# A change to a kernel

A Trainium2 kernel in raw Bass. Each change is traced through the code before it is run; then its result is given, and at the end why.

## The inputs

From the reference program:

~~~python
D_MODEL = 1024
BATCH = 1
SEQ = 512
DEPTH = 2
N_EVEN = (DEPTH + 1) // 2
N_ODD = DEPTH // 2
RMS_EPS = 1e-6
D_FF = 2816
MAX_POS_OFFSET = 1024
GLA_HEADS = 4
GLA_DK = 128
GLA_DV = 256
GLA_QK = GLA_HEADS * GLA_DK
GLA_V = GLA_HEADS * GLA_DV
GLA_GATE_RANK = 16
GLA_GATE_NORMALIZER = 16.0
GLA_CHUNK = 64
SSM_HEADS = 16
SSM_HEADDIM = 64
SSM_DINNER = SSM_HEADS * SSM_HEADDIM
SSM_GROUPS = 4
SSM_DSTATE = 128
SSM_CONV = 4
SSM_CHUNK = 64
SSM_CONV_DIM = SSM_DINNER + 2 * SSM_GROUPS * SSM_DSTATE
AB_SPLITS = (GLA_QK, GLA_QK, GLA_V, GLA_V, GLA_GATE_RANK, SSM_DINNER, SSM_CONV_DIM, SSM_HEADS)
AB_IN = sum(AB_SPLITS)
AB_CAT = GLA_V + SSM_DINNER
MLA_HEADS = 8
MLA_Q_RANK = 384
MLA_KV_RANK = 256
MLA_NOPE = 128
MLA_ROPE = 64
MLA_V = 128
MLA_QK = MLA_NOPE + MLA_ROPE
MLA_DOWN = MLA_Q_RANK + MLA_KV_RANK + MLA_ROPE
ROPE_THETA = 10000.0
ATTN_BLOCK = 128
kernel_name = "hybrid_gla_ssd_mla_macaron"
~~~

The reference program's inputs, by name, type and shape:

~~~text
x: float32 [1, 512, 1024]
positions: int32 [1, 512]
ffn1_pre_norm: float32 [2, 1024]
ffn1_w_gate: float32 [2, 1024, 2816]
ffn1_w_up: float32 [2, 1024, 2816]
ffn1_w_down: float32 [2, 2816, 1024]
ffn1_post_norm: float32 [2, 1024]
mix_pre_norm: float32 [2, 1024]
mix_post_norm: float32 [2, 1024]
ffn2_pre_norm: float32 [2, 1024]
ffn2_w_gate: float32 [2, 1024, 2816]
ffn2_w_up: float32 [2, 1024, 2816]
ffn2_w_down: float32 [2, 2816, 1024]
ffn2_post_norm: float32 [2, 1024]
ab_w_in: float32 [1, 1024, 6176]
gla_w_gate2: float32 [1, 16, 512]
gla_b_gate2: float32 [1, 512]
gla_norm: float32 [1, 256]
ssm_conv_w: float32 [1, 4, 2048]
ssm_conv_b: float32 [1, 2048]
ssm_dt_bias: float32 [1, 16]
ssm_a_log: float32 [1, 16]
ssm_d: float32 [1, 16]
ssm_norm: float32 [1, 1024]
ab_w_out: float32 [1, 2048, 1024]
mla_w_down: float32 [1, 1024, 704]
mla_q_norm: float32 [1, 384]
mla_w_uq: float32 [1, 384, 1536]
mla_kv_norm: float32 [1, 256]
mla_w_ukv: float32 [1, 256, 2048]
mla_w_o: float32 [1, 1024, 1024]
~~~

## The kernel

This version passes the check below. Parts that the changes do not touch are left out, as marked.

~~~python
from contextlib import ExitStack
import numpy as np
import concourse.bass as bass
from concourse import mybir
F32 = mybir.dt.float32
F32R = mybir.dt.float32r
I32 = mybir.dt.int32
U8 = mybir.dt.uint8
ALU = mybir.AluOpType
ACT = mybir.ActivationFunctionType
AX_X = mybir.AxisListType.X
ds = bass.ds
P = 128
T = 512
NC = T // P
D = 1024
DK = D // P
F = 2816
FT = F // P
EPS = 1e-6
N_FFN = 4
N_SUB = 6
EVEN, ODD = 1, 4
GH, GDV = 4, 256
RANK = 16
SPANS = (64, 32, 16, 8, 4, 2, 1)
SH, SV, SG = 16, 64, 4
# ... lines 28 to 34 stand in the diff
FIRST = ("gate_up0", "qk_small", "gate_up1", "gate_up2", "latent", "gate_up3")
LAST = ("down0", "even_out", "down1", "down2", "odd_out", "down3")
SCORE_SCALE = (P + ROPE) ** -0.5
PAIRS = FT // 2
GROUPS = (PAIRS + 1) // 2
HALF_T = T // 2
def plan_down():
    order = []
    for m in range(GROUPS):
        order += [(name, m) for name in (("M1", "M6", "M5") if m == GROUPS - 1 else ("M6", "M5", "M1"))]
    for m in range(GROUPS - 2):
        order += [("M7", m), ("M3", m)]
    order += [(name, m) for name in ("M7", "M3") for m in (GROUPS - 2, GROUPS - 1)]
    return order + [("M4", m) for m in range(GROUPS)] + [("M2", m) for m in range(GROUPS)]
DOWN = plan_down()
DOWN_AT = {item: n for n, item in enumerate(DOWN)}
WEIGHT_ROW = {"M1": 0, "M3": 2, "M2": 3}
SUM_ROW = {"M5": 0, "M7": 1, "M6": 2, "M4": 3}
UNIT = {"M1": 0, "M5": 1, "M6": 2, "M4": 0, "M2": 1, "M7": 2, "M3": 3}
BANK = {"M1": 6, "M2": 6, "M6": 2, "M7": 2, "M4": 2, "M5": 4, "M3": 4}
PHASE_A = 3 * GROUPS
# ... lines 56 to 65 stand in the diff
TURN = (TURN_1, TURN_2, 2 * np.pi - TURN_1 - TURN_2)
PI_BELOW = float(np.nextafter(np.float32(np.pi), np.float32(0)))
def plan_stages():
    ffn = [[(f"gate_up{f}", 2 * FT), (f"down{f}", len(DOWN))] for f in range(N_FFN)]
    groups = [stage for g in range(SG) for stage in ((f"xbc{g}", 4), (f"z{g}", 2))]
    even = [("qk_small", 2 * GH + 1), ("vg", 16)] + groups + [("even_out", 16)]
    odd = [("latent", 6), ("up", 9), ("odd_out", 8)]
    stages, first = {}, 0
    for name, slots in ffn[0] + even + ffn[1] + ffn[2] + odd + ffn[3]:
        stages[name] = (first, slots)
        first += slots
    return stages, first
def plan_ring(stages, total):
    inner = set()
    for name in ["qk_small", "vg", "latent", "up"] + [name for g in range(SG) for name in (f"xbc{g}", f"z{g}")]:
        inner |= set(range(stages[name][0], sum(stages[name])))
    for name, count in (("even_out", 6), ("odd_out", 4)):
        inner |= set(range(stages[name][0], stages[name][0] + count))
    user, buffer, before = [None] * RING, [], []
# ... lines 85 to 95 left out
    at = {}
# ... lines 97 to 126 left out
def build_trunk(nc, dram, sums, spilled, out):
    stages, total_slots = plan_stages()
    buffer_of, slot_before = plan_ring(stages, total_slots)
    norms = plan_norms()
    first_slot = [stages[name][0] for name in FIRST] + [total_slots]
    last_slot = [stages[name][0] for name in LAST]
    half_slots = [stages[name][1] // 2 for name in LAST]
    tail_slot = [last_slot[s] + 2 * half_slots[s] - TAIL for s in range(N_SUB)]
    with ExitStack() as ctx:
        def sb(name, shape, dt=F32):
            return ctx.enter_context(nc.sbuf_tensor(name, shape, dt))
        def sem(name):
            return ctx.enter_context(nc.semaphore(name))
# ... lines 140 to 142 left out
        ident = sb("ident", [P, P])
        ones = sb("ones", [P, P])
        stats = sb("stats", [P, 8, N_SUB + 1, NC])
        x = sb("x", [P, NC, D])
        raw = [sb(f"raw{r}", [P, D]) for r in range(RAW)]
        w_hi = [sb(f"w_hi{r}", [P, D], F32R) for r in range(INNER)]
        w_lo = [sb(f"w_lo{r}", [P, D], F32R) for r in range(INNER)]
        temps, = parts(("temps", 8, T, F32))
        for r in range(INNER, RING):
            w_hi.append(sb(f"w_hi{r}", [P, D], F32R))
            w_lo.append(sb(f"w_lo{r}", [P, D], F32R))
        scaled = [temps[:, b, :] for b in range(2)]
        other = [temps[:, 2 + b, :] for b in range(2)]
        square_sum = temps[:, 4, :]
        diag = other[1].rearrange("p (c t) -> p c t", c=NC)
        late_rows, = parts(("late_rows", 2, T, F32))
        gain_pre = sb("gain_pre", [P, D])
        early_rows, = parts(("early_rows", 2, T, F32))
        gain_post = sb("gain_post", [P, D])
        SSF0, SSF1, MEANF, RF, SSX0, SSX1, MEANX, RX = range(8)
        def stat(what, b, c):
            return stats[:, what, b, c:c + 1]
        AROWS = 2 * FT
        normed, update = parts(("normed", DK, T, F32), ("update", DK, T, F32))
        h_hi = sb("h_hi", [P, DK, T], F32R)
        h_lo = sb("h_lo", [P, DK, T], F32R)
        cat, = parts(("cat", AROWS, T, F32R))
        o_lo, _, o_hi = parts(("o_lo", MH, T, F32R), ("before_o_hi", 4, T, F32), ("o_hi", MH, T, F32R))
# ... lines 171 to 177 stand in the diff
        rstd_col = sb("rstd_col", [P, NC])
        minus_half = sb("minus_half", [P, NC])
        conv_w = mixer_cols[:, 0:64].rearrange("p (i k) -> p i k", k=4)
        conv_b = mixer_cols[:, 64:80]
        gla_bias = mixer_cols[:, 80:84]
        gla_gain = mixer_cols[:, 84:86]
        ssm_gain = mixer_cols[:, 94:102]
        dt_bias = mixer_cols[0:DT_ROWS, 102:103]
        a_log = mixer_cols[0:DT_ROWS, 103:104]
        head_one = mixer_cols[0:DT_ROWS, 110:126]
        head_cum = mixer_cols[0:DT_ROWS, 126:142]
        source_scale, source_bias = mixer_cols[0:DT_ROWS, 142:143], mixer_cols[0:DT_ROWS, 143:144]
        latent_gain = mixer_cols[:, 104:109]
        inv_freq = mixer_cols[:, 109:110]
        def rows(region, at, count=1):
            return region[:, at:at + count, :].rearrange("p r t -> p (r t)")
        def squares_before(b, what, c):
            if b == 0:
                return 2 * c + 2
            order = ["F0", "X0", "F1", "X1", "F2", "X2", "F3", "X3"]
            at = order[:order.index(f"{what}{c}") + 1]
            if b == N_SUB:
                return 8 + 16 * (b - 1) + NC + c + 1
            return 8 + 16 * (b - 1) + NC + sum(2 if name[0] == "X" else 1 for name in at)
        chunks_before = [sum(1 if r in FFN_OF else NC - 1 for r in range(s)) for s in range(N_SUB)]
# ... lines 203 to 212 stand in the diff
        def four(row):
            return row.rearrange("p (k t) -> p k t", k=4)
        V_ROWS, G_ROWS, Q, K, LOG_A, SMALL = 0, 8, 16, 20, 24, 28
        CAT_HEAD, CAT_GROUP = (30, 34, 0, 8), (4, 12, None, 20)
        Z_ROWS = (28, 29, 42, 43)
        cat_hi_row = [CAT_HEAD[h] + m for h in range(GH) for m in range(2)]
        cat_lo_row = [CAT_HEAD[h] + 2 + m for h in range(GH) for m in range(2)]
        for g in range(SG):
            cat_hi_row += list(Z_ROWS[:2]) if g == 2 else [CAT_GROUP[g], CAT_GROUP[g] + 1]
            cat_lo_row += list(Z_ROWS[2:]) if g == 2 else [CAT_GROUP[g] + 2, CAT_GROUP[g] + 3]
        small, dt_rows, far1, far2, exp_cum = [rows(a_rows, n)[0:DT_ROWS, :] for n in (SMALL, 29, 43, 38, 39)]
        cum_early = rows(a_rows, 42)[0:DT_ROWS, :]
        gate2 = rows(a_rows, 32)
        HALF_P = P // 2
        MASKS = len(SPANS) * HALF_P + P
        masks_in = rows(a_rows, 34, 2)[:, 0:MASKS]
# ... lines 229 to 292 left out
        gain_pre_in, gain_post_in = sem("gain_pre_in"), sem("gain_post_in")
        x_in = [sem(f"x_in{c}") for c in range(NC)]
        consts_made, gain_row_in, gain_spread = sem("consts_made"), sem("gain_row_in"), sem("gain_spread")
        raw_in = [sem(f"raw_in{r}") for r in range(RAW)]
        hi_done, lo_done = sem("hi_done"), sem("lo_done")
        slot_done, chunk_done = sem("slot_done"), sem("chunk_done")
        square_done = sem("square_done")
        update0_done, update1_done = sem("update0_done"), sem("update1_done")
        meanf_ready, rf_ready = sem("meanf_ready"), sem("rf_ready")
        x_ready = sem("x_ready")
        meanx_ready, rx_ready = sem("meanx_ready"), sem("rx_ready")
        normed_ready, turned = sem("normed_ready"), sem("turned")
        h_hi_ready, h_lo_ready = sem("h_hi_ready"), sem("h_lo_ready")
        sums_ready, mean_ready, rstd_col_ready = sem("sums_ready"), sem("mean_ready"), sem("rstd_col_ready")
        diag_ready, spread_ready, rstd_ready = sem("diag_ready"), sem("spread_ready"), sem("rstd_ready")
        silu_done = sem("silu_done")
# ... lines 309 to 315 stand in the diff
        e1_done, v_done, u2_done = sem("e1_done"), sem("v_done"), sem("u2_done")
        c22_done, u3_done, c12_done = sem("c22_done"), sem("u3_done"), sem("c12_done")
        c21_done, c11_done = sem("c21_done"), sem("c11_done")
        def uses(f, j, ring):
            return f * len(range(j % ring, PAIRS, ring)) + j // ring
        dve_step, act_step, stored = sem("dve_step"), sem("act_step"), sem("stored")
        tile_taken, small_taken, vg_taken, z_taken = sem("tile_taken"), sem("small_taken"), sem("vg_taken"), sem("z_taken")
        tokens_done = sem("tokens_done")
        conv_started, conv_step, conv_done = sem("conv_started"), sem("conv_step"), sem("conv_done")
        x_silu, bc_silu = sem("x_silu"), sem("bc_silu")
        decay_logits, logit_ready, softplus_ready = sem("decay_logits"), sem("logit_ready"), sem("softplus_ready")
        log_a_ready = sem("log_a_ready")
        gla_diff, gla_decay, gla_factors = sem("gla_diff"), sem("gla_decay"), sem("gla_factors")
        gla_products, gla_merged, states_ready = sem("gla_products"), sem("gla_merged"), sem("states_ready")
        keys_turned, keys_taken = sem("keys_turned"), sem("keys_taken")
        gla_out, head_squares, head_gated, head_turned = sem("gla_out"), sem("head_squares"), sem("head_gated"), sem("head_turned")
# ... lines 332 to 353 left out
        up_first = stages["up"][0]
        tile_signals, tiles_inside = [], 0
        for kind, _, m, at, _ in odd_tiles:
            end = at + {"k": KR, "q": QR, "v": KR * NC}[kind] - 1
            if end == up_end[end // 8] and (kind != "v" or m == NC - 1):
                tile_signals.append((slot_done, up_first + end // 8 + 1))
# ... lines 360 to 364 left out
        stream = stages["vg"][0]
        DECAY_BANKS = (4, 5, 5, 4)
        INNER_END = last_slot[EVEN] + 6
        @block.sync
        def _(sp):
            def load(n, src):
                if n >= RAW:
                    sp.wait_ge(lo_done, n - RAW + 1)
                sp.dma_start(raw[n % RAW][:, :], src[:, :]).then_inc(raw_in[n % RAW], 16)
            def load_pair(n, f, name, m):
                if name in SUM_ROW:
                    for j in range(2 * m, min(2 * m + 2, PAIRS)):
                        sp.wait_ge(job_out[j % 2], 16 * (uses(f, j, 2) + 1))
                source, row = (sums[f], SUM_ROW[name]) if name in SUM_ROW else (dram[f"w_down{f}"], WEIGHT_ROW[name])
                count = min(2, PAIRS - 2 * m)
# ... lines 380 to 402 stand in the diff
                sp.wait_ge(normed_ready, 8 * s)
                if s == EVEN + 1:
                    sp.wait_ge(group_turned, 2 * SG)
                sp.dma_start(gain_pre[:, :], dram["gains"][s:s + 1, :].to_broadcast([P, D])).then_inc(gain_pre_in, 16)
            def load_gain_post(s):
                if s:
                    sp.wait_ge(update1_done, NC * s)
                if s == EVEN:
                    sp.wait_ge(group_turned, 2 * SG)
                sp.dma_start(gain_post[:, :], dram["gains"][N_SUB + s:N_SUB + s + 1, :].to_broadcast([P, D])).then_inc(gain_post_in, 16)
            load_x(0)
            load_x(1)
            load(0, dram["w_gate_up0"][0])
            load(1, dram["w_gate_up0"][1])
# ... lines 417 to 422 stand in the diff
                    first, slots = stages[name]
                    for n in range(RAW if first == 0 else 0, slots):
                        if name.startswith("down"):
# ... lines 426 to 442 stand in the diff
                            load_gain_post(s)
            for c in range(NC):
                for half in range(2):
                    sp.wait_ge(x_ready, 8 * (N_SUB - 1) + 2 * c + half + 1)
                    sp.dma_start(out[c * P:c * P + P, half * T:half * T + T], x[:, c, half * T:half * T + T]).then_inc(stored, 16)
            sp.wait_ge(stored, 16 * 2 * NC)
        @block.gpsimd
        def _(pool):
            nc.gpsimd.memset(ones[:, :], 1.0).then_inc(consts_made, 1)
            nc.gpsimd.memset(minus_half[:, :], -0.5).then_inc(consts_made, 1)
            pool.wait_ge(consts_made, 2)
            def split_low(n):
                pool.wait_ge(lo_done, n)
                pool.wait_ge(hi_done, n + 1)
                nc.gpsimd.tensor_tensor(w_lo[buffer_of[n]][:, :], raw[n % RAW][:, :],
                                        w_hi[buffer_of[n]][:, :].bitcast(F32), ALU.subtract).then_inc(lo_done, 1)
            def split_some(name, start, stop):
                for n in range(start, stop):
                    split_low(stages[name][0] + n)
# ... lines 462 to 483 left out
                    split_some("up", 1, 5)
                    power(norms["q_latent"], rstd_q)
                    split_some("up", 5, 9)
                    split_some("odd_out", 0, INNER)
        @block.scalar
        def _(act):
            steps = [0]
            def after(ins):
                steps[0] += 1
                ins.then_inc(act_step, 1)
                act.wait_ge(act_step, steps[0])
            def copy(to, source, scale=1.0):
                return nc.scalar.activation(to, source, ACT.Copy, scale=scale)
            def split_high(n):
                act.wait_ge(raw_in[n % RAW], 16 * (n // RAW + 1))
# ... lines 499 to 504 stand in the diff
                squares[0] += 1
                if n >= 2:
                    act.wait_ge(square_done, n - 1)
                to_junk = four(junk[n % 2][:, :]) if len(source.shape) == 3 else junk[n % 2][:, :]
                nc.scalar.activation(to_junk, source, ACT.Square, scale=1.0 / 32.0, accum_out=to).then_inc(square_done, 1)
            def square0(b, c):
                if b - 1 in FFN_OF:
                    f = FFN_OF[b - 1]
                    act.wait_ge(c22_done if c < 2 else c12_done, 2 * f + c % 2 + 1)
                    mean_square(chunk(update, c, 1), stat(SSF0, b, c))
                    return
                act.wait_ge(slot_done, last_slot[b - 1] + half_slots[b - 1])
                mean_square(ps[:, c, :], stat(SSF0, b, c))
            def wait_chunk(b, c):
                if c < NC - 1:
                    act.wait_ge(chunk_done, chunks_before[b - 1] + c + 1)
                else:
                    act.wait_ge(slot_done, first_slot[b])
            def square1(b, c):
                if b - 1 in FFN_OF:
                    act.wait_ge(c21_done if c < 2 else c11_done, 2 * FFN_OF[b - 1] + c % 2 + 1)
# ... lines 526 to 540 left out
            def boundary(b):
                first = first_slot[b]
# ... lines 543 to 563 left out
                if b - 1 in FFN_OF:
# ... lines 565 to 567 left out
                if b - 1 in FFN_OF:
# ... lines 569 to 575 left out
                if b == ODD:
                    act.dma_start(angle[0].bitcast(I32), dram["positions"].to_broadcast([P, T])).then_inc(odd_in, 16)
                    act.dma_start(causal, dram["causal"]).then_inc(odd_in, 16)
                    act.dma_start(turn_mat, dram["turn"]).then_inc(odd_in, 16)
# ... lines 580 to 587 left out
            def out_stage(s, n, done=0):
                for j in range(done, max(2 * half_slots[s] - TAIL, half_slots[s] + 1)):
                    stop = min(last_slot[s] + j + 1 + RING, first_slot[s + 1] + 2, total_slots)
                    while n < stop and (slot_before[n] is None or slot_before[n] <= last_slot[s] + j):
                        split_high(n)
                        n += 1
                    if j == half_slots[s]:
                        for c in range(NC):
                            square0(s + 1, c)
                assert n == min(first_slot[s + 1] + 2, total_slots), (s, n, first_slot[s + 1])
            def ffn(f, s):
                first = first_slot[s]
                for tile in range(FT):
                    j, odd_tile = divmod(tile, 2)
                    act.wait_ge(slot_done, first + 2 * tile + 1)
                    if tile >= 2:
                        act.wait_ge(a_ready, FT * f + tile - 1)
                    nc.scalar.activation(silu_rows[odd_tile], ps[:, (4 + 2 * tile) % 8, :], ACT.Silu).then_inc(silu_done, 1)
                    split_high(first + 2 * tile + RING)
                    split_high(first + 2 * tile + 1 + RING)
# ... lines 608 to 616 stand in the diff
                        for c in range(2):
                            copy(chunk(update, 2 + c, 0), four(ps[:, BANK["M1"] + c, :])).then_inc(e1_done, 1)
                    stop = min(at + k + 1 + RING, total_slots)
                    while n < stop and slot_before[n] <= at + k:
                        split_high(n)
                        n += 1
                    for j in range(PAIRS):
                        if k == REFINED_AFTER[j]:
                            act.wait_ge(back_in[j % 4], 16 * (uses(f, j, 4) + 1))
# ... lines 626 to 631 stand in the diff
                    if k == C12_AFTER + 2:
                        square0(s + 1, 2)
                        square0(s + 1, 3)
                assert n == min(first_slot[s + 1], total_slots), (s, n, first_slot[s + 1])
            def even():
                first = first_slot[EVEN]
                upcoming = {"slot": first + 4, "block": 0, "tile": 0, "z": 0, "x": 0, "bc": 0}
                def take(n):
                    act.wait_ge(slot_done, first + n + 1)
                    h, is_query = (n - 1) // 2, n % 2 == 1
                    copy(rows(a_rows, (Q if is_query else K) + h), ps[:, qk_bank(n), :],
                         float(P) ** -0.5 if is_query else 1.0).then_inc(tile_taken, 1)
                def split_to(place):
                    while upcoming["slot"] < min(stream + place // 8 + 4, INNER_END):
                        split_high(upcoming["slot"])
                        upcoming["slot"] += 1
                def wait_tokens(block, c, slots):
                    if c < NC - 1:
                        act.wait_ge(tokens_done, 3 * block + c + 1)
                    else:
                        act.wait_ge(slot_done, slots)
                def take_blocks(place):
                    while upcoming["block"] < 4 and 32 * (upcoming["block"] + 1) <= place:
# ... lines 655 to 662 left out
                def take_z(place):
                    while upcoming["z"] < SG and gates_end[upcoming["z"]] <= place:
                        g = upcoming["z"]
                        for half in range(2):
                            if half:
                                act.wait_ge(slot_done, stream + gates_end[g] // 8)
# ... lines 669 to 672 left out
                def conv_to(place):
                    while upcoming["tile"] < 16 and tile_end[upcoming["tile"]] <= place:
                        n = upcoming["tile"]
                        of = conv_column(n)
                        act.wait_ge(slot_done, stream + tile_end[n] // 8)
# ... lines 678 to 694 left out
                def clear(place):
                    take_blocks(place)
                    conv_to(place)
                    take_z(place)
                def keep_up(place):
                    clear(place)
                    for g in range(SG):
                        if tile_end[4 * g + 1] + 3 <= place:
                            silu_x(g)
                        if tile_end[4 * g + 3] + 3 <= place:
                            silu_bc(g)
                    split_to(place)
# ... lines 707 to 837 left out
            def odd():
                first = first_slot[ODD]
                def take_latent(n):
                    act.wait_ge(slot_done, first + n + 1)
# ... lines 842 to 930 left out
            act.dma_start(gain_row, dram["gains"][0:1, :]).then_inc(gain_row_in, 16)
            act.dma_start(ident[:, :], dram["ident"]).then_inc(consts_in, 16)
            for s in range(N_SUB):
                boundary(s)
                if s == 0:
                    act.dma_start(mixer_cols[:, 0:144], dram["mixer_cols"]).then_inc(cols_in, 16)
                if s == EVEN:
                    act.wait_ge(cols_in, 16)
                    act.wait_ge(update1_done, NC)
                    act.dma_start(masks_in, dram["level_mask"]).then_inc(even_in, 16)
                    act.dma_start(tri, dram["tri"]).then_inc(even_in, 16)
                    act.dma_start(gate2[A_LOW:A_LOW_AGAIN + RANK, :], dram["gate2"]).then_inc(even_in, 16)
                    even()
                elif s == ODD:
                    odd()
                else:
                    ffn(FFN_OF[s], s)
            boundary(N_SUB)
        @block.tensor
        def _(pe):
# ... lines 951 to 990 left out
            def first_four(s):
                first = first_slot[s]
# ... lines 993 to 1004 left out
                for half in range(2):
                    pe.wait_ge(h_lo_ready, 8 * s + 4 * half + 4)
                    for m in range(2 if (s, half) == (0, 0) else 0, 4):
# ... lines 1008 to 1016 left out
                        if half:
                            last.then_inc(slot_done, 1)
                        elif s and m == 0:
                            turn_chunk(s, 2)
                        elif m == 2:
                            turn_chunk(s, 3)
            def first_half(s, source, source_ready):
                for j in range(half_slots[s]):
                    n = last_slot[s] + j
                    slot_ready(n)
                    for part in range(2):
                        k = 2 * j + part
                        source_ready(k)
                        for c in range(NC):
# ... lines 1031 to 1036 left out
                            if part == 1 and c == NC - 1:
                                last.then_inc(slot_done, 1)
                            yield
            def second_half(s, source):
                first, slots = last_slot[s], half_slots[s]
                for j in range(slots - TAIL):
# ... lines 1043 to 1049 left out
                    last.then_inc(slot_done, 1)
                for c in range(NC):
                    for j in range(slots - TAIL, slots):
# ... lines 1053 to 1059 left out
                        if c == NC - 1:
                            last.then_inc(slot_done, 1)
# ... lines 1062 to 1067 left out
            def down_product(f, n, name, part, j, c):
                hi_at = UNIT[name] * HALF_T + c * P
                lo_at = hi_at + (3 if name in ("M1", "M5", "M6") else 4) * HALF_T
                return token_products(BANK[name] + c, n, part, pair(j)[:, hi_at:hi_at + P], pair(j)[:, lo_at:lo_at + P], j == 0, j == PAIRS - 1)
            def bank_free(f, name, c):
                if c == 0 and name in ("M6", "M5", "M1"):
                    pe.wait_ge(a_ready, FT * f + {"M6": FT - 2, "M5": FT - 1, "M1": FT}[name])
# ... lines 1075 to 1083 left out
            def down(f, s):
                at = last_slot[s]
                tail = DOWN_AT["M2", GROUPS - TAIL]
                for k, (name, m) in enumerate(DOWN[:tail]):
                    slot_ready(at + k)
                    for part in range(min(2, PAIRS - 2 * m)):
                        j = 2 * m + part
                        if name in ("M6", "M5", "M1"):
                            pe.wait_ge(first_lo, PAIRS * f + j + 1)
                        else:
                            pe.wait_ge(second_lo, PAIRS * f + j + 1)
# ... lines 1095 to 1098 left out
                    last.then_inc(slot_done, 1)
                for c in range(2):
                    for k in range(tail, len(DOWN)):
# ... lines 1102 to 1104 left out
                        for part in range(min(2, PAIRS - 2 * m)):
                            last = down_product(f, at + k, name, part, 2 * m + part, c)
                        if c:
                            last.then_inc(slot_done, 1)
# ... lines 1109 to 1114 left out
            def ffn(f, s):
                first = first_slot[s]
                first_four(s)
                for n in range(4, 2 * FT):
                    if n >= 8:
                        pe.wait_ge(a_ready, FT * f + (n - 8) // 2 + 1)
# ... lines 1121 to 1123 left out
                    last.then_inc(slot_done, 1)
                down(f, s)
            def even():
# ... lines 1127 to 1132 left out
                def tile(n, bank):
                    slot_ready(n)
                    for block in range(DK):
                        last = products(bank, n, block * P, h_hi[:, block, :], h_lo[:, block, :], block == 0, block == DK - 1)
                        if block == DK - 1:
                            last.then_inc(slot_done, 1)
                        yield
                def token_tiles(first, free):
                    for n in range(4):
                        slot_ready(first + n)
                        for c in range(NC):
                            for part in range(2):
# ... lines 1145 to 1148 left out
                                if c == NC - 1 and part == 1:
                                    last.then_inc(slot_done, 1)
                                elif block == DK - 1:
                                    last.then_inc(tokens_done, 1)
                                yield
                def gates(g):
                    first = stream + gates_end[g] // 8 - 2
                    for n in range(2):
                        slot_ready(first + n)
                        b = buffer_of[first + n]
                        for c in range(NC):
# ... lines 1160 to 1162 left out
                            for part in range(4):
# ... lines 1164 to 1167 left out
                                if c == NC - 1 and part == 3:
                                    last.then_inc(slot_done, 1)
                                elif block == DK - 1:
# ... lines 1171 to 1173 left out
                def projections():
                    for n in range(4, 9):
                        if n == 8:
                            pe.wait_ge(tile_taken, QK0 + 4)
                        yield from tile(first_slot[s] + n, qk_bank(n))
# ... lines 1179 to 1181 left out
                    for g in range(SG):
                        for m in range(4):
# ... lines 1184 to 1186 left out
                            elif m < 2:
# ... lines 1188 to 1194 left out
                def project_to(place):
                    while placed[0] < place:
# ... lines 1197 to 1359 left out
            def odd():
                s = ODD
                first = first_slot[ODD]
                free = {4: (latent_lo_ready, 1), 5: (latent_lo_ready, 2), 6: (krope_taken, 1), 7: (latent_lo_ready, 3),
                        0: (latent_lo_ready, 4), 1: (latent_square, QR + KR)}
                def latent(n):
# ... lines 1366 to 1368 left out
                    last.then_inc(slot_done, 1)
# ... lines 1370 to 1385 left out
                def tile(u):
# ... lines 1387 to 1390 left out
                    for n in range(blocks):
# ... lines 1392 to 1402 left out
                        if kind != "v" and n < blocks - 1 and at == up_end[at // 8]:
                            last.then_inc(slot_done, 1)
# ... lines 1405 to 1433 left out
                def turned_block(n, bank, at, kc, queries):
                    for place, qt in enumerate(queries):
                        source = probs[n % 2][:, PROBS_AT[qt] + kc * P:PROBS_AT[qt] + kc * P + P]
                        last = nc.tensor.transpose(ps[:, bank, at + place * P:at + place * P + P], source, ident[:, :])
# ... lines 1438 to 1504 left out
            for s in range(N_SUB):
                if s == EVEN:
                    even()
                elif s == ODD:
                    odd()
                else:
                    ffn(FFN_OF[s], s)
        @block.vector
        def _(dve):
# ... lines 1514 to 1528 left out
            def split_low(n):
                dve.wait_ge(hi_done, n + 1)
                tt(w_lo[buffer_of[n]][:, :], raw[n % RAW][:, :], w_hi[buffer_of[n]][:, :].bitcast(F32),
                   ALU.subtract).then_inc(lo_done, 1)
            def update0(b, c):
                dve.wait_ge(square_done, 8 + 16 * (b - 1) + c + 1)
                dve.wait_ge(gain_post_in, 16 * b)
                if b - 1 in FFN_OF:
# ... lines 1537 to 1540 left out
            def update1(b, c):
                dve.wait_ge(square_done, squares_before(b, "F", c))
                ts(stat(MEANF, b, c), stat(SSF0, b, c), stat(SSF1, b, c), EPS, ALU.add, ALU.add).then_inc(meanf_ready, 1)
                if b - 1 in FFN_OF:
# ... lines 1545 to 1548 left out
            def add_c11(b, c):
                if c < NC - 1:
                    dve.wait_ge(chunk_done, chunks_before[b - 1] + 1)
                else:
                    dve.wait_ge(slot_done, first_slot[b])
# ... lines 1554 to 1579 left out
            def boundary(b):
                first = first_slot[b]
# ... lines 1582 to 1618 left out
                if b - 1 in FFN_OF:
# ... lines 1620 to 1624 left out
                if b - 1 in FFN_OF:
# ... lines 1626 to 1654 left out
                    split_low(first + 4)
                    split_low(first + 5)
            def out_stage(s, n, done=0):
                if s == ODD:
                    dve.wait_ge(lo_done, n)
                for j in range(done, max(2 * half_slots[s] - TAIL, half_slots[s] + 1)):
                    stop = min(last_slot[s] + j + 1 + RING, first_slot[s + 1] + 2, total_slots)
                    while n < stop and (slot_before[n] is None or slot_before[n] <= last_slot[s] + j):
                        split_low(n)
                        n += 1
                    if j == half_slots[s]:
                        for c in range(NC):
                            update0(s + 1, c)
            def ffn(f, s):
                first = first_slot[s]
                for tile in range(FT):
# ... lines 1671 to 1687 stand in the diff
                    if odd_tile:
                        settle()
                        stt(s2, s1, -1.0, a11, ALU.mult, ALU.subtract).then_inc(first_sums, 1)
                        dve.wait_ge(first_sums, PAIRS * f + j + 1)
                        stt(s4, a12, -1.0, s2, ALU.mult, ALU.subtract).then_inc(second_sums, 1)
# ... lines 1693 to 1701 stand in the diff
                dve.wait_ge(job_in[j % 2], 16 * (uses(f, j, 2) + 1))
                signal(tt(b11, b11, b12, ALU.add))
                after(tt(b12, b12, b22, ALU.add))
                after(tt(b22, b11, b22, ALU.add))
                tt(b21, b22, b21, ALU.add).then_inc(weight_sums, 1)
            def down_stage(f, s, n):
                at = last_slot[s]
                def add_bank(to, source, name, c, done):
                    tt(to, source, four(ps[:, BANK[name] + c, :]), ALU.add).then_inc(done, 1)
                for k in range(C21_AFTER + 1):
                    if k == U2_AFTER:
                        dve.wait_ge(slot_done, at + U2_AFTER + 1)
                        for c in range(2):
                            dve.wait_ge(e1_done, 2 * f + c + 1)
                            add_bank(chunk(update, c, 0), chunk(update, 2 + c, 0), "M6", c, u2_done)
                    if k == V_AFTER:
                        dve.wait_ge(slot_done, at + V_AFTER + 1)
# ... lines 1719 to 1721 left out
                    if k == C22_AFTER:
                        dve.wait_ge(slot_done, at + C22_AFTER + 1)
                        for c in range(2):
                            dve.wait_ge(v_done, 2 * f + c + 1)
                            add_bank(chunk(update, c, 1), chunk(update, 2 + c, 1), "M7", c, c22_done)
                            add_bank(chunk(update, c, 0), chunk(update, c, 0), "M7", c, u3_done)
                    if k == C12_AFTER:
                        dve.wait_ge(slot_done, at + C12_AFTER + 1)
                        for c in range(2):
                            dve.wait_ge(c22_done, 2 * f + c + 1)
                            add_bank(chunk(update, 2 + c, 1), chunk(update, 2 + c, 1), "M3", c, c12_done)
                    if k == C21_AFTER:
                        dve.wait_ge(slot_done, at + C21_AFTER + 1)
                        for c in range(2):
                            dve.wait_ge(u3_done, 2 * f + c + 1)
                            add_bank(chunk(update, c, 0), chunk(update, c, 0), "M4", c, c21_done)
                    stop = min(at + k + 1 + RING, total_slots)
                    while n < stop and slot_before[n] <= at + k:
                        split_low(n)
# ... lines 1741 to 1748 stand in the diff
                               ALU.subtract).then_inc(second_lo, 1)
                    if C12_AFTER < k <= C12_AFTER + NC:
                        update0(s + 1, k - C12_AFTER - 1)
            def even():
                first = first_slot[EVEN]
                upcoming = {"slot": first + 4, "tile": 0}
                def split_to(place):
                    while upcoming["slot"] < min(stream + place // 8 + 4, INNER_END):
                        split_low(upcoming["slot"])
                        upcoming["slot"] += 1
                def conv_to(place):
                    while upcoming["tile"] < 16 and tile_end[upcoming["tile"]] <= place:
                        n = upcoming["tile"]
                        of, row = conv_column(n), rows(a_rows, conv_row(n))
                        dve.wait_ge(conv_started, n + 1)
                        for back in (1, 2, 3):
                            if back > 1:
                                dve.wait_ge(conv_step, 2 * n + back - 1)
                            stt(row[:, back:T], ps[:, conv_bank(n), 0:T - back], conv_w[:, of, 3 - back:4 - back], row[:, back:T],
                                ALU.mult, ALU.add).then_inc(conv_step if back < 3 else conv_done, 1)
                        upcoming["tile"] += 1
                def keep_up(place):
                    conv_to(place)
                    split_to(place)
# ... lines 1773 to 1814 left out
                def head(h):
# ... lines 1816 to 1903 left out
                    elif h == 1:
# ... lines 1905 to 1981 left out
                dve.wait_ge(slot_done, first + 1)
# ... lines 1983 to 2116 left out
            for s in range(N_SUB):
# ... lines 2118 to 2121 left out
                elif s == ODD:
                    odd()
                else:
                    ffn(FFN_OF[s], s)
# ... lines 2126 to 2150 left out
def lay_out(a):
# ... lines 2152 to 2156 left out
    for f in range(N_FFN):
        ffn, layer = ("ffn1", "ffn2")[f % 2], f // 2
        gate, up = blocks_of(a[ffn + "_w_gate"][layer]), blocks_of(a[ffn + "_w_up"][layer])
        arrays[f"w_gate_up{f}"] = np.stack([gate, up], axis=1).reshape(2 * FT, P, D)
        down = a[ffn + "_w_down"][layer].reshape(PAIRS, 2, P, 2, T)
        arrays[f"w_down{f}"] = np.stack([down[:, 0, :, 0], down[:, 0, :, 1], down[:, 1, :, 1], down[:, 1, :, 0]], axis=2)
# ... lines 2163 to 2182 left out
    down = a["mla_w_down"][0]
    kv_at, rope_at = QR * P, (QR + KR) * P
    arrays["w_latent"] = blocks_of(np.concatenate([down[:, kv_at:rope_at], down[:, rope_at:], down[:, rope_at:], down[:, :kv_at]], axis=1))
# ... lines 2186 to 2188 left out
    for kind, i, m, block, _ in plan_odd()[0]:
        if kind == "k":
            up[block:block + KR] = ukv[:, 2 * i + m, :P].reshape(KR, P, P)
        elif kind == "q":
            w = np.concatenate([uq[:, 2 * i, P:], uq[:, 2 * i + 1, P:]], axis=1) if m == 0 else uq[:, 2 * i + m - 1, :P]
            up[block:block + QR] = w.reshape(QR, P, P)
        elif m == 0:
# ... lines 2196 to 2218 left out
def kernel(**inputs):
# ... lines 2220 to 2223 left out
    dram = {k: nc.dram_tensor("in_" + k, v.shape, mybir.dt.from_np(v.dtype), kind="ExternalInput").ap() for k, v in arrays.items()}
    out = nc.dram_tensor("out_x", (T, D), F32, kind="ExternalOutput").ap()
    sums = [nc.dram_tensor(f"sums{f}", (PAIRS, P, 4, T), F32, kind="Internal").ap() for f in range(N_FFN)]
    spilled = [nc.dram_tensor(f"spilled{f}", (PAIRS, P, 2 * T), F32, kind="Internal").ap() for f in range(N_FFN)]
    build_trunk(nc, dram, sums, spilled, out)
    result = run_bass_kernel_spmd(nc, [{"in_" + k: v for k, v in arrays.items()}], core_ids=[0])
    return result.results[0]["out_x"][None]
~~~

## The check

Each version is built for the chip and then run in the instruction-level simulator with its race detector on. The run must end, and the outputs must be finite and agree with the reference within bounds. A version can fail by a data race, a semaphore race, a deadlock, NaN or inf, wrong values, a read of memory that it has not written, or a refusal by the build. The simulator fills memory that was never written with NaN and refuses most reads of bytes that still belong to an earlier tile. The race detector takes semaphore waits and drains, with what follows from them, as order. Queue order serves between TensorE's matmuls and transposes, except in the row-tile case below; on another engine it does not order a compute instruction's write after an earlier compute instruction's read, whatever the distance. It also counts as data races, when nothing orders them, two engines on one PSUM bank and 32-partition quadrant, reads included; two matmuls from different row tiles of one tiling mode into one bank and quadrant; and two Pool instructions in which different Q7 cores both read or both write the same 16 partitions, the cores being counted from each operand's start partition. A wait on an engine's compute instruction covers its earlier compute instructions. Most reads of SBUF or PSUM bytes last written under another tensor's name are refused, padding included.

## Change 1, to the kernel above

~~~diff
--- before.py
+++ after.py
@@ -28,7 +28,7 @@
 A_LOW, A_LOW_AGAIN, DT_ROWS = 64, 96, 64
 AHEAD = 7
 MH, QR, KR, ROPE = 8, 3, 2, 64
-RAW = 3
+RAW = 4
 RING, INNER = 6, 4
 TAIL = 4
 FFN_OF = {0: 0, 2: 1, 3: 2, 5: 3}
@@ -56,10 +56,8 @@
 E1_AFTER, V_AFTER, U2_AFTER = [DOWN_AT[name, GROUPS - 1] for name in ("M1", "M5", "M6")]
 C22_AFTER, C12_AFTER, C21_AFTER = [DOWN_AT[name, GROUPS - 1] for name in ("M7", "M3", "M4")]
 REFINED_AFTER = [3 * (j // 2) + 3 + j % 2 for j in range(PAIRS)]
-JOB_LOAD = [min(4 * j + 11, 49) for j in range(PAIRS)]
-JOB_STORE = [min(4 * j + 16, 53) for j in range(PAIRS)]
-SPILL = [4 * j + 13 for j in range(PAIRS)]
-RELOAD = [2 * FT + 9 if j < 4 else 2 * FT + 14 + 3 * ((j - 4) // 2) + j % 2 for j in range(PAIRS)]
+JOB_PAIRS = (6, 2)
+RELOAD_AFTER = [j // 2 for j in range(4)] + [REFINED_AFTER[j] + 1 for j in range(PAIRS - 4)]
 ROUND = 1.5 * 2 ** 23
 TURN_1 = 6.28125
 TURN_2 = float(np.float32(round((2 * np.pi - TURN_1) * 2 ** 20) / 2 ** 20))
@@ -171,7 +169,7 @@
         _, latent_hi, latent_lo = parts(("before_latent", 32, T, F32), ("latent_hi", 5, T, F32R), ("latent_lo", 5, T, F32R))
         a_rows, = parts(("a_rows", AROWS, T, F32))
         a_split = sb("a_split", [P, AROWS, T], F32R)
-        extra = sb("extra", [P, 6, T])
+        extra = sb("extra", [P, 4, T])
         junk = [sb(f"junk{n}", [P, T], U8) for n in range(2)]
         mixer_cols = sb("mixer_cols", [P, 172])
         mean = sb("mean", [P, NC])
@@ -203,10 +201,9 @@
         def pair(j):
             return rows(a_split, 4 * j, 4)
         spare_rows = a_rows.rearrange("p (j r) t -> p j r t", r=4)
-        job_rows = [spare_rows[:, 4 * b:4 * b + 4, 3, :] for b in range(2)]
-        silu_rows = [rows(a_rows, 4 * (8 + b) + 3) for b in range(2)]
-        first_raw = rows(extra, 0, 2)
-        second_raw = [rows(extra, 2 + 2 * p, 2) for p in range(2)]
+        silu_rows = [rows(a_rows, 4 * b + 3) for b in range(2)]
+        job_rows = [spare_rows[:, JOB_PAIRS[b]:JOB_PAIRS[b] + 4, 3, :] for b in range(2)]
+        first_raw, second_raw = rows(extra, 0, 2), rows(extra, 2, 2)
         back = [rows(normed, 2 * q, 2) for q in range(4)]
         def chunk(tensor, c, half):
             return tensor[:, 4 * half:4 * half + 4, c * P:c * P + P]
@@ -309,7 +306,7 @@
         a_ready = sem("a_ready")
         first_sums, second_sums = sem("first_sums"), sem("second_sums")
         first_hi, first_lo, second_hi, second_lo = sem("first_hi"), sem("first_lo"), sem("second_hi"), sem("second_lo")
-        spill_out = [sem(f"spill_out{p}") for p in range(2)]
+        spill_out = sem("spill_out")
         back_in = [sem(f"back_in{q}") for q in range(4)]
         job_in, job_out = [sem(f"job_in{b}") for b in range(2)], [sem(f"job_out{b}") for b in range(2)]
         weight_sums = sem("weight_sums")
@@ -380,23 +377,6 @@
                 sp.wait_ge(lo_done, n - RAW + 1)
                 sp.dma_start(raw[n % RAW][:, 0:count * T].rearrange("p (j t) -> p j t", t=T),
                              source[2 * m:2 * m + count, :, row, :].rearrange("j p t -> p j t")).then_inc(raw_in[n % RAW], 16)
-            def load_job(f, j):
-                if uses(f, j, 2):
-                    sp.wait_ge(job_out[j % 2], 16 * uses(f, j, 2))
-                sp.dma_start(job_rows[j % 2], dram[f"w_down{f}"][j]).then_inc(job_in[j % 2], 16)
-            def store_job(f, j):
-                sp.wait_ge(weight_sums, PAIRS * f + j + 1)
-                sp.dma_start(sums[f][j], job_rows[j % 2]).then_inc(job_out[j % 2], 16)
-            def spill(f, j):
-                sp.wait_ge(second_sums, PAIRS * f + j + 1)
-                sp.dma_start(spilled[f][j], second_raw[j % 2]).then_inc(spill_out[j % 2], 16)
-            def reload(f, j):
-                sp.wait_ge(spill_out[j % 2], 16 * (uses(f, j, 2) + 1))
-                if j < 4:
-                    sp.wait_ge(slot_done, stages[f"down{f}"][0])
-                else:
-                    sp.wait_ge(second_lo, PAIRS * f + j - 3)
-                sp.dma_start(back[j % 4], spilled[f][j]).then_inc(back_in[j % 4], 16)
             def load_x(c):
                 sp.dma_start(x[:, c, :], dram["x"][c * P:c * P + P, :]).then_inc(x_in[c], 16)
             def load_gain_pre(s):
@@ -417,6 +397,7 @@
             load_x(2)
             load(2, dram["w_gate_up0"][2])
             load_x(3)
+            load(3, dram["w_gate_up0"][3])
             for s in range(N_SUB):
                 names = [n for n in stages if first_slot[s] <= stages[n][0] < first_slot[s + 1]]
                 for name in names:
@@ -426,17 +407,6 @@
                             load_pair(first + n, FFN_OF[s], *DOWN[n])
                         else:
                             load(first + n, dram["w_" + name][n])
-                        if s in FFN_OF:
-                            place = first + n - first_slot[s]
-                            for j in range(PAIRS):
-                                if place == JOB_STORE[j]:
-                                    store_job(FFN_OF[s], j)
-                                if place == SPILL[j]:
-                                    spill(FFN_OF[s], j)
-                                if place == JOB_LOAD[j]:
-                                    load_job(FFN_OF[s], j)
-                                if place == RELOAD[j]:
-                                    reload(FFN_OF[s], j)
                         if first + n == (last_slot[s] + 11 if s == EVEN else first_slot[s] + 8) and s + 1 < N_SUB:
                             load_gain_pre(s + 1)
                         if first + n == {EVEN: last_slot[s] + 11, ODD: last_slot[s]}.get(s, first_slot[s] + 7):
@@ -499,6 +469,21 @@
                 if slot_before[n] is not None:
                     act.wait_ge(slot_done, slot_before[n] + 1)
                 copy(w_hi[buffer_of[n]][:, :], raw[n % RAW][:, :]).then_inc(hi_done, 1)
+            def load_job(f, j):
+                if uses(f, j, 2):
+                    act.wait_ge(job_out[j % 2], 16 * uses(f, j, 2))
+                act.dma_start(job_rows[j % 2], dram[f"w_down{f}"][j]).then_inc(job_in[j % 2], 16)
+            def store_job(f, j):
+                act.wait_ge(weight_sums, PAIRS * f + j + 1)
+                act.dma_start(sums[f][j], job_rows[j % 2]).then_inc(job_out[j % 2], 16)
+            def spill(f, j):
+                act.wait_ge(second_sums, PAIRS * f + j + 1)
+                act.dma_start(spilled[f][j], second_raw).then_inc(spill_out, 16)
+            def reload(f, j):
+                act.wait_ge(spill_out, 16 * (PAIRS * f + j + 1))
+                if j >= 4:
+                    act.wait_ge(second_lo, PAIRS * f + j - 3)
+                act.dma_start(back[j % 4], spilled[f][j]).then_inc(back_in[j % 4], 16)
             squares = [0]
             def mean_square(source, to):
                 n = squares[0]
@@ -608,9 +593,21 @@
                     if odd_tile:
                         act.wait_ge(first_sums, PAIRS * f + j + 1)
                         copy(pair(j)[:, 0:3 * HALF_T], first_raw[:, HALF_T:4 * HALF_T]).then_inc(first_hi, 1)
+                        if j:
+                            store_job(f, j)
+                        if j + 1 < PAIRS:
+                            load_job(f, j + 1)
+                    elif j == 0:
+                        load_job(f, 0)
+                    else:
+                        spill(f, j - 1)
+                        if j == 1:
+                            store_job(f, 0)
+                spill(f, PAIRS - 1)
                 down_stage(f, s, last_slot[s] + RING)
             def down_stage(f, s, n):
                 at = last_slot[s]
+                act.wait_ge(slot_done, at)
                 for k in range(C21_AFTER + 1):
                     if k == E1_AFTER:
                         act.wait_ge(slot_done, at + E1_AFTER + 1)
@@ -626,6 +623,9 @@
                             act.wait_ge(first_lo, PAIRS * f + PAIRS)
                             act.wait_ge(slot_done, at + 3 * (j // 2) + 3)
                             copy(pair(j)[:, 0:4 * HALF_T], back[j % 4]).then_inc(second_hi, 1)
+                    for j in range(PAIRS):
+                        if k == RELOAD_AFTER[j]:
+                            reload(f, j)
                     if k == C12_AFTER + 1:
                         square0(s + 1, 0)
                         square0(s + 1, 1)
@@ -1671,17 +1671,17 @@
                     j, odd_tile = divmod(tile, 2)
                     dve.wait_ge(silu_done, FT * f + tile + 1)
                     dve.wait_ge(slot_done, first + 2 * tile + 2)
-                    raw_pair = second_raw[j % 2] if odd_tile else first_raw
+                    raw_pair = second_raw if odd_tile else first_raw
                     if not odd_tile and PAIRS * f + j:
                         dve.wait_ge(first_lo, PAIRS * f + j)
-                    if odd_tile and uses(f, j, 2):
-                        dve.wait_ge(spill_out[j % 2], 16 * uses(f, j, 2))
+                    if odd_tile and PAIRS * f + j:
+                        dve.wait_ge(spill_out, 16 * (PAIRS * f + j))
                     tt(raw_pair[:, 0:2 * HALF_T], silu_rows[odd_tile], ps[:, (5 + 2 * tile) % 8, :], ALU.mult).then_inc(a_ready, 1)
                     split_low(first + 2 * tile + RING)
                     if odd_tile:
                         dve.wait_ge(a_ready, FT * f + tile + 1)
                         a21, a11, s1, s2 = [first_raw[:, n * HALF_T:(n + 1) * HALF_T] for n in range(4)]
-                        a22, a12, s3, s4 = [second_raw[j % 2][:, n * HALF_T:(n + 1) * HALF_T] for n in range(4)]
+                        a22, a12, s3, s4 = [second_raw[:, n * HALF_T:(n + 1) * HALF_T] for n in range(4)]
                         signal(tt(s1, a22, a21, ALU.subtract))
                         signal(tt(s3, a11, a21, ALU.subtract))
                     split_low(first + 2 * tile + 1 + RING)
@@ -1693,9 +1693,10 @@
                         dve.wait_ge(first_hi, PAIRS * f + j + 1)
                         tt(pair(j)[:, 3 * HALF_T:6 * HALF_T], first_raw[:, HALF_T:4 * HALF_T], pair(j)[:, 0:3 * HALF_T].bitcast(F32),
                            ALU.subtract).then_inc(first_lo, 1)
+                        if j == 0:
+                            sum_weights(f, 0)
                     elif tile:
-                        sum_weights(f, j - 1)
-                sum_weights(f, PAIRS - 1)
+                        sum_weights(f, j)
                 down_stage(f, s, last_slot[s] + RING)
             def sum_weights(f, j):
                 b11, b12, b22, b21 = [job_rows[j % 2][:, n, :] for n in range(4)]
@@ -1741,8 +1742,8 @@
                         n += 1
                     for j in range(PAIRS):
                         if k == REFINED_AFTER[j]:
-                            if j == 0:
-                                for b in range(2):
+                            for b in range(2):
+                                if j == JOB_PAIRS[b]:
                                     dve.wait_ge(job_out[b], 16 * len(range(b, PAIRS, 2)) * (f + 1))
                             dve.wait_ge(second_hi, PAIRS * f + j + 1)
                             tt(pair(j)[:, 4 * HALF_T:8 * HALF_T], back[j % 4], pair(j)[:, 0:4 * HALF_T].bitcast(F32),
~~~

### Trace

1. The diff in order.
 - `RAW` 3→4: a fourth `raw` buffer and `raw_in` semaphore.
 - The SP schedule tables (`JOB_LOAD`, `JOB_STORE`, `SPILL`, `RELOAD`) give way to `JOB_PAIRS` and `RELOAD_AFTER`.
 - `extra` 6→4 rows.
 - `silu_rows` move to row 3 of pairs 0 and 1, `job_rows` to row 3 of pairs 6-9 and 2-5, and `second_raw` becomes one buffer.
 - `spill_out` becomes one semaphore.
 - The four job, spill and reload helpers leave SP; `load(3)` is added.
 - The helpers reappear on ACT, called in `ffn` and `down_stage`, with a new `act.wait_ge(slot_done, at)`.
 - On DVE, the `spill_out` waits, the place of `sum_weights` and the `job_out` wait change.

2. Space. `raw` gains 1024·4 = 4096 B per partition. `extra` loses 2·512·4 = 4096 B. The net is zero. Other uses of `extra` would sit in left-out lines; none printed reaches row 4.

3. Four raw buffers. SP loads n after `lo_done >= n - 3`, so slot n-4 has been split low, and that split waited for `hi_done`. `load` 0 to 3 are unconditional, and the first-stage loop starts at n = 4 because it reads `range(RAW if first == 0 else 0, slots)`. ACT waits for `16 * (n // RAW + 1)`; n = 4 needs 32 on `raw_in[0]`, and its load follows the first split of that buffer. One load per semaphore is in flight. Space, count and order agree.

4. Can the looser look-ahead mix Pool and DVE increments of `lo_done`? Pool's `split_low` waits `lo_done >= n`. DVE resumes after Pool in the odd stage, where `out_stage` has `dve.wait_ge(lo_done, n)`. The printed hand-over is closed.

5. Job chain, first trips of `ffn`. ACT tile 0 issues `load_job(f, 0)`. Tile 1 does `first_hi`, then `load_job(f, 1)`. DVE tile 1 waits for `first_hi`, writes `first_lo`, and runs `sum_weights(f, 0)`, which needs only load 0. ACT tile 2 does `spill(f, 0)` (needs `second_sums` 1, from DVE tile 1) and `store_job(f, 0)` (needs `weight_sums` 1). DVE tile 2 then runs `sum_weights(f, 1)` on load 1. ACT tile 3 stores 1 and loads 2 after `job_out[0] >= 16`, the store issued at tile 2. No wait points forward.

6. Middle and last trips. At ACT tile 11, j = 5, `store_job(5)` waits for `weight_sums` 6, produced at DVE tile 10 from the load at ACT tile 9. `load_job(6)` waits for `job_out[0] >= 48`, stores 0, 2 and 4. At tile 21, `store_job(10)` waits for `weight_sums` 11 from DVE tile 20; no load 11 follows. After the loop, `spill(f, 10)` follows `second_sums` 11. With f = 1, `uses(1, 0, 2)` = 6, so `load_job` waits for 96, exactly the six even stores of f = 0.

7. Could ACT and DVE block each other? ACT performs both `split_high` calls before any of the new waits, and DVE's two `split_low` calls at that tile need just those. DVE's odd tile waits `spill_out >= 16*(11f+j)`, whose DMA ACT issued at tile 2j (for j = 0 and f > 0, after the previous pass's loop), before the Silu of tile 2j+1. Every edge points back.

8. The single `second_raw`. DVE's first write for pair j is the odd-tile product after spill j-1 has landed. `spill` reads after `second_sums`, whose instruction is the last writer, and the wait covers the earlier DVE writes. Only one spill is in flight, so the shared `spill_out` cannot be met by a different spill. The Trainium skill's DMA page warns that two DMAs in flight on one semaphore can fill each other's count; here spill j+1 needs `second_sums` j+2, which needs spill j complete.

9. New places of scratch rows. First-half operands fill `pair(j)[:, 0:6*HALF_T]`, three rows, so row 3 is free until refinement writes `4*HALF_T:8*HALF_T`. `job_rows[1]` is on pairs 2-5; DVE waits for all five odd stores of this pass at j = 2. `job_rows[0]` is on pairs 6-9; the wait for six even stores comes at j = 6. Refinement goes in ascending j, so both waits precede the first overwrite.

10. Silu rows on pairs 0 and 1: DVE refines pair 0 at k = 3. DVE's last read of them is tile 21. ACT waits for `first_lo` 11(f+1), a later DVE instruction, before `second_hi`, and DVE waits for `second_hi`. Both the read and the Silu write are ordered.

11. Next FFN: ACT's first Silu and `load_job(f, 0)` touch rows 3, 27, 31, 35 and 39 after `slot_done >= first + 1`. PE's earlier reads of `pair`, `cat` or `o_lo`/`o_hi` come before that count. DVE refinement writes precede it through `second_lo`. Some mixer reads by other engines are in left-out lines. The new DMA is issued earlier in the stage than SP's place 11, but only after PE has consumed the new `h_hi`, itself made after the previous stage's outputs.

12. Reload. `back` lies on `normed`, which by the `parts` order shares bytes with `h_hi`. The removed wait for j < 4 was `slot_done` at the down stage's first slot; `act.wait_ge(slot_done, at)` at the head of `down_stage` has the same value. Reloads 0,1 go at k = 0, 2,3 at k = 1; refinement of 0 is at k = 3. Reload 4 is at k = 4 and waits for `second_lo` 11f+1, which DVE does at k = 3 after ACT's `second_hi` at k = 3. Reload 10 comes at k = 13, waits for pair 6 (k = 12), and is used at k = 18. In every case the issue precedes the `back_in` wait, and old readers of the buffer are covered.

13. Could reload stall ACT while DVE needs a split? DVE at k = 3 needs only splits with `slot_before <= at + 3`, which ACT did at k ≤ 3. U2 and later steps come at k ≥ 16, past the last reload.

14. SP's sums. `load_pair` still waits for `job_out` of both pairs. The ffn loop splits at most down slots 0-5, needing pairs 0-3, stored by tile 7; slot 0 is first split at tile 19. Later pairs are stored by tile 21. No SP wait blocks a gate/up load needed by those stores.

15. Names and operands: job data are written and read through `a_rows`, refined operands through `a_split`, reloads through `normed`. DMAs from ACT with plain copies are legal, and shapes are unchanged.

16. Weighing. The riskiest new access is the early ACT-issued DMA into `job_rows[0]`, closed by ACT's `slot_done` wait at tile 0 and, at the other end, by `if j == JOB_PAIRS[b]:` with its `job_out` wait. The single `second_raw` is closed by the `spill_out` wait. No fault follows from the printed lines; residual risk lies in left-out uses of `extra` and of the mixer rows. The forecast is a pass.

Verdict before the run: it passes the check (chance of passing: 84 in 100).

### Result

The version passed the check.

## Why change 1 passed

A near version deadlocked:

~~~text
DeadlockException: Deadlock detected!
simulate(): machine quiescent with 66 timeline(s) still parked — deadlock:
  core 0 I-1145: parked on SemWait { wait: SyncWait { sync_type: semaphore, id: 124, ant_name: Some("meanf_ready"), wait_mode: sem_ge_imm, wait_value: Some(1), wait_reg: None }, receive_overhead_ns: 35 }
  core 0 I-1334: parked on SemWait { wait: SyncWait { sync_type: semaphore, id: 116, ant_name: Some("raw_in3"), wait_mode: sem_ge_imm, wait_value: Some(16), wait_reg: None }, receive_overhead_ns: 8 }
[cut]
~~~

From that version to this one:

~~~diff
--- before.py
+++ after.py
@@ -398,4 +398,5 @@
             load(2, dram["w_gate_up0"][2])
             load_x(3)
+            load(3, dram["w_gate_up0"][3])
             for s in range(N_SUB):
                 names = [n for n in stages if first_slot[s] <= stages[n][0] < first_slot[s + 1]]
~~~

The easiest break is the fourth `raw` buffer, since three printed lines must agree on its count. With `RAW = 4`, the first-stage loop `range(RAW if first == 0 else 0, slots)` starts at slot 4, so slots 0 to 3 must be loaded by hand. `load(3, dram["w_gate_up0"][3])` supplies the one that the old three loads did not cover.

The near version differs only by that line. There nothing issues slot 3. ACT's `split_high(3)` waits for `16 * (3 // 4 + 1)` = 16 on `raw_in[3]`, which fits the parked wait on `raw_in3`, value 16. The next load into that buffer is slot 7, and it waits for `lo_done` 4. Slot 3 must be split before that, so the wait can never be met. The parked `meanf_ready` wait for 1 is likely a consequence: `update1` supplies that count only at a later boundary.

The deciding rule comes from the code, and the message shows its effect: each wait needs an increment that does not depend on it. The moved job DMAs keep to it too. A store waits for sums made from an earlier load, and `spill` j waits for `second_sums` j+1 before DVE may refill `second_raw`.

On a chip. No chip run of this version is shown, and a pass in the simulator leaves that open.

The trace in hindsight. The forecast was right. Step 3 decided it: it names loads 0 to 3 as unconditional, the loop's start at 4 and the count of 32 for slot 4, which is the point where the near version stopped. The counts of steps 6, 12 and 14 recompute: 48 and 96 on `job_out[0]`, reload 10 at k = 13 for use at k = 18, and down slot 0 split at tile 19.

Steps 2, 4, 11 and 12 rested partly on left-out lines: other uses of `extra`, the remaining Pool splits, mixer readers, and `parts`, whose definition is left out, so that the overlap with `h_hi` was inferred from the order of its calls. The pass settles those doubts for the simulator only.

To carry over. When a ring of load buffers grows and the loop's start is tied to its size, check that the loads written out by hand cover every slot below the new start, because a missing one leaves its semaphore wait unmet.
